# A change to a kernel

A Trainium2 kernel in Tile for eight cores. Each change is traced through the code before it is run; then its result is given, and at the end why.

## The inputs

From the reference program:

~~~python
D_MODEL = 1024
BATCH = 1
SEQ = 1024
DEPTH = 1
N_MEM = 256
D_FF = 2816
D_POOL = 512
POOL_WINDOWS = (2, 4, 8, 16)
N_POOL_GROUPS = len(POOL_WINDOWS)
POOL_GROUP = D_POOL // N_POOL_GROUPS
D_SSM = 256
SSM_GROUP = 16
N_SSM_GROUPS = D_SSM // SSM_GROUP
SSM_STATE = 64
N_XHEADS = 4
XHEAD_DIM = D_MODEL // N_XHEADS
D_IN = D_POOL + D_SSM + 2 * D_MODEL
EPS = 1e-6
kernel_name = "hybrid_pool_s5_gated_encoder_layer"
~~~

The reference program's inputs, by name, type and shape, before any split over the cores:

~~~text
x: bfloat16 [1, 1024, 1024]
mem: bfloat16 [1, 256, 1024]
ffn1_norm: bfloat16 [1, 1024]
ffn1_w_gate: bfloat16 [1, 1024, 2816]
ffn1_w_up: bfloat16 [1, 1024, 2816]
ffn1_w_down: bfloat16 [1, 2816, 1024]
mix_norm: bfloat16 [1, 1024]
w_in: bfloat16 [1, 1024, 2816]
pool_w: bfloat16 [1, 4, 128, 128]
pool_scale: bfloat16 [1, 512]
w_pool_proj: bfloat16 [1, 512, 1024]
ssm_a_re: bfloat16 [1, 2, 16, 64]
ssm_a_im: bfloat16 [1, 2, 16, 64]
ssm_log_dt: bfloat16 [1, 2, 16]
ssm_b_re: bfloat16 [1, 2, 16, 64, 16]
ssm_b_im: bfloat16 [1, 2, 16, 64, 16]
ssm_c_re: bfloat16 [1, 2, 16, 16, 64]
ssm_c_im: bfloat16 [1, 2, 16, 16, 64]
ssm_d: bfloat16 [1, 256]
w_glu_val: bfloat16 [1, 256, 1024]
w_glu_gate: bfloat16 [1, 256, 1024]
w_mix_out: bfloat16 [1, 1024, 1024]
xattn_norm: bfloat16 [1, 1024]
mem_norm: bfloat16 [1, 1024]
w_q: bfloat16 [1, 1024, 1024]
w_kv: bfloat16 [1, 1024, 2048]
w_xo: bfloat16 [1, 1024, 1024]
ffn2_norm: bfloat16 [1, 1024]
ffn2_w_gate: bfloat16 [1, 1024, 2816]
ffn2_w_up: bfloat16 [1, 1024, 2816]
ffn2_w_down: bfloat16 [1, 2816, 1024]
final_norm: bfloat16 [1024]
~~~

## The kernel

This version passes the check below. Parts that the changes do not touch are left out, as marked.

~~~python
import contextlib
import math
import concourse.bass as bass
from concourse import mybir
from concourse.libnrt import ArmIdentity, get_dma_mask_from_physical
from concourse.replica_groups import get_hbm_peer
F32 = mybir.dt.float32
BF16 = mybir.dt.bfloat16
F16 = mybir.dt.float16
AF = mybir.ActivationFunctionType
ALU = mybir.AluOpType
AX = mybir.AxisListType
ALL = [list(range(8))]
C8 = ("core_a", "core_b", "hbm")
P = 128
D = 1024
FF = 1408
FFB = [(0, 512), (512, 512), (1024, 384)]
EPS = 1e-6
WINDOWS = (2, 4, 8, 16)
T = 8
NCH = 128
MAGIC = 12582912.0
SYNC = mybir.DependencyInfo(mybir.DependencyClass.Sync, mybir.DependencyReason.DATA)
# ... lines 25 to 42 left out
def kernel(tc, ins, outs):
    nc = tc.nc
    out = outs[0]
    V, S, G, PE, SY = nc.vector, nc.scalar, nc.gpsimd, nc.tensor, nc.sync
    with tc.sbuf_pool(name="wts", bufs=1) as wp, tc.sbuf_pool(name="cst", bufs=1) as cp, \
# ... lines 48 to 51 left out
        def load(dst, src, depth=2):
            d = SY.dma_start(out=dst, in_=src)
            if len(bulk) >= depth:
                tc.add_manual_dep(d.ins, bulk[-depth].ins.name, SYNC, reason="shallow DMA queue")
            bulk.append(d)
        x_par = op_.tile([P, D], BF16, tag="s1", name="x_par")
        x_own = op_.tile([P, D], BF16, tag="x1", name="x_own")
        spid = SY.partition_id()
        def load_x(t, r):
            SY.dma_start(out=t[:], in_=ins["x"][0, bass.ds(r, P), :].rearrange("(c j) d -> j c d", j=8))
        rows = cp.tile([8, P], BF16, name="rows")
        rowsa = cp.tile([8, P], BF16, name="rowsa")
        rows2 = cp.tile([36, P], BF16, name="rows2")
        load_x(x_par, ((spid + 1) % 2) * P)
        load_x(x_own, (spid % 2) * P)
        def wtile(tag, k, n):
            return wp.tile([P, k, n], BF16, tag=tag, name=f"w_{tag}")
        def wsrc(src):
            return src.rearrange("(k p) n -> p k n", p=P)
        def load_w(tag, src, k, n, depth=2):
            t = wtile(tag, k, n)
            load(t[:], wsrc(src), depth)
            return t
        def load_ffn(pre, tags, ctags, depth, mid=None):
            g, u, d = [], [], []
            for i, (o, n) in enumerate(FFB):
                for l, nm, tag in ((g, "_w_gate", tags[2 * i]), (u, "_w_up", tags[2 * i + 1])):
# ... lines 79 to 90 left out
                    else:
                        l.append(load_w(tag, src, 8, n, depth))
            for i, (k0, kn) in enumerate([(0, 4), (4, 4), (8, 3)]):
                d.append(load_w(ctags[i], ins[pre + "_w_down"][0, k0 * P:(k0 + kn) * P, :], kn, D))
            return g, u, d
        w1 = load_ffn("ffn1", ["A0", "A1", "A2", "A3", "A4", "A5"], ["C0", "C1", "C2"], 4, True)
        for h in range(2):
            S.dma_start(out=rowsa[0:4, h * 64:(h + 1) * 64], in_=ins["ssm_a_re"][0].rearrange("d g p -> (d g) p"))
            S.dma_start(out=rowsa[4:8, h * 64:(h + 1) * 64], in_=ins["ssm_a_im"][0].rearrange("d g p -> (d g) p"))
        pidt = cp.tile([P, 8], F32, name="pidt")
        pidf = cp.tile([P, 1], F32, name="pidf")
        base = cp.tile([P, 1], F32, name="base")
        tcol = kp.tile([P, P], F32, tag="dg", name="tcol")
        tloc = op_.tile([P, P], F32, tag="cg", name="tloc")
        hio = cp.tile([P, 1], mybir.dt.int32, name="hio")
        hi8 = cp.tile([P, 1], mybir.dt.int32, name="hi8")
        hp = cp.tile([P, 1], F32, name="hp")
        h8 = cp.tile([P, 1], F32, name="h8")
        pj, pc = (cp.tile([P, 1], mybir.dt.int32, name=n) for n in ("pj", "pc"))
        pjf, pcf = (cp.tile([P, 1], F32, name=n) for n in ("pjf", "pcf"))
        dloc = kp.tile([P, P], F32, tag="dg", name="dloc")
        htok = cp.tile([P, 1], F32, name="htok")
        dhal = op_.tile([P, P], F32, tag="sgm", name="dhal")
        own = cp.tile([P, 1], F32, name="own")
        own2 = cp.tile([P, 1], F32, name="own2")
        band = cp.tile([P, 4, P], F16, name="band")
        bandh = cp.tile([P, 4, P], F16, name="bandh")
        ptok = cp.tile([P, 1], F32, name="ptok")
        icnt = cp.tile([P, 4], F32, name="icnt")
        ilo = cp.tile([P, 4], F32, name="ilo")
# ... lines 121 to 124 left out
        idf = cp.tile([P, P], F32, name="idf")
        V.memset(idf[:], 0.0)
        onesb = op_.tile([P, 256], BF16, tag="gst", name="onesb")
        V.memset(onesb[:], 1.0)
        nhalf = cp.tile([P, 1], F32, name="nhalf")
        V.memset(nhalf[:], -0.5)
        eps = cp.tile([P, 1], F32, name="eps")
        V.memset(eps[:], EPS)
        onesf = cp.tile([P, P], F32, name="onesf")
# ... lines 134 to 136 left out
        ld = cp.tile([P, 4], BF16, name="ld")
        G.dma_start(out=ld[:], in_=ins["ssm_log_dt"][0].rearrange("d g -> (d g)").partition_broadcast(P))
        idb = cp.tile([P, P], BF16, name="idb")
        V.tensor_copy(out=idb[:], in_=idf[:])
        idh = cp.tile([P, P], F16, name="idh")
        V.tensor_copy(out=idh[:], in_=idf[:])
        b1 = cp.tile([P, 4, 16], BF16, name="b1")
        b2 = cp.tile([P, 4, 16], BF16, name="b2")
        crow = cp.tile([P, P], BF16, name="crow")
        dsk = cp.tile([16, 2], BF16, name="dsk")
        memt = op_.tile([P, 2, D], BF16, tag="m4", name="memt")
# ... lines 148 to 154 left out
        def small_loads():
            for i, n in enumerate(["mix_norm", "xattn_norm", "ffn2_norm", "mem_norm"]):
                G.dma_start(out=rows2[i * 8:(i + 1) * 8, :], in_=ins[n][0, :].rearrange("(k p) -> k p", p=P))
            G.dma_start(out=rows2[32:36, :], in_=ins["pool_scale"][0, :].rearrange("(k p) -> k p", p=P))
            G.dma_start(out=memt[:], in_=ins["mem"][0].rearrange("(m p) d -> p m d", p=P))
            G.dma_start(out=dsk[:], in_=ins["ssm_d"][0, :].rearrange("(g h) -> h g", h=16))
        def tps(dt=BF16):
            return pt.tile([P, 1024], dt, tag="tp", name="tp")
        class two:
            def __init__(self, name):
                self.t = [pp.tile([P, 512], F32, tag="gu", name=name) for _ in range(2)]
            def __getitem__(self, i):
                return self.t[i[1]][(i[0], *i[2:])]
        def bc(ap, n):
            return ap.unsqueeze(2).broadcast_to([ap.shape[0], ap.shape[1], n])
        def mean_square(srcs, name):
            junk = op_.tile([P, D], BF16, tag="junk", name="junk")
            ss = cp.tile([P, 4], F32, name=name + "_ss")
            pre = eps
            for i, src in enumerate(srcs):
                S.activation(out=junk[:, 0:src.shape[1]], in_=src, func=AF.Square, scale=D ** -0.5,
                             accum_out=ss[:, i:i + 1])
                if i + 1 < len(srcs):
                    pre2 = cp.tile([P, 1], F32, name=f"{name}_pre{i}")
# ... lines 179 to 181 left out
            ms = cp.tile([P, 1], F32, name=name + "_ms")
            V.tensor_tensor(out=ms[:], in0=ss[:, n:n + 1], in1=pre[:], op=ALU.add)
            return ms
        def rstd(srcs, name):
            ms = mean_square(srcs, name)
            r = cp.tile([P, 1], F32, name=name + "_r")
            G.tensor_tensor(out=r[:], in0=ms[:], in1=nhalf[:], op=ALU.pow)
            return r
        def transpose_gain(src, gain, dst, acts=False):
            ps = tps(src.dtype)
            ident = idh if src.dtype == F16 else idb
            for k in range(8):
                PE.transpose(ps[:, k * P:(k + 1) * P], src[:, k * P:(k + 1) * P], ident[:])
            for h in range(2):
                pv = ps[:].rearrange("p (k t) -> p k t", k=8)[:, 4 * h:4 * h + 4, :]
                o = dst[:, 4 * h:4 * h + 4, :]
                if gain is None:
                    (S.copy if acts and h else V.tensor_copy)(out=o, in_=pv)
                else:
                    V.tensor_tensor(out=o, in0=pv, in1=bc(gain[:, 4 * h:4 * h + 4], P), op=ALU.mult)
        def keep_warm(bank, n):
            for _ in range(n):
                PE.matmul(bank, lhsT=idh[:], rhs=band[:].rearrange("p g t -> p (g t)"), start=True, stop=True)
        def tr_half(src, h, gain, dst, act=False):
            tp = tps(src.dtype)
            ident = idh if src.dtype == F16 else idb
            for k in range(4):
                PE.transpose(tp[:, k * P:(k + 1) * P], src[:, (4 * h + k) * P:(4 * h + k + 1) * P], ident[:])
            pv = tp[:, 0:512].rearrange("p (k t) -> p k t", k=4)
            o = dst[:, 4 * h:4 * h + 4, :]
            if gain is None:
                (S.copy if act else V.tensor_copy)(out=o, in_=pv)
            elif act:
                for k in range(4):
                    S.activation(out=o[:, k, :], in_=pv[:, k, :], func=AF.Copy, scale=gain[:, 4 * h + k:4 * h + k + 1])
            else:
                V.tensor_tensor(out=o, in0=pv, in1=bc(gain[:, 4 * h:4 * h + 4], P), op=ALU.mult)
        def pump(gen, budget):
            while budget > 0:
                cost = next(gen, "stop")
                if cost == "stop":
                    return
                budget -= cost
        class Ffn:
            def __init__(self, w, pump):
                self.w, self.late, self.pump = w, [], pump
            def unit(self, b, hT, r, hidT, mid=None, ps=None):
                o, n = FFB[b]
# ... lines 230 to 235 left out
                if mid:
                    mid()
                if self.pump:
                    self.pump()
                self.up(b, ps, r, self.gate(b, ps, r), hidT)
            def gate(self, b, ps, r):
                n = FFB[b][1]
                sg = kp.tile([P, 512], F32, tag="sg", name="sg")
                S.activation(out=sg[:, 0:n], in_=ps[:, 0, 0:n], func=AF.Silu, scale=r)
                return sg
            def up(self, b, ps, r, sg, hidT):
                o, n = FFB[b]
                hid = kp.tile([P, 512], BF16, tag="hid", name="hid")
                V.scalar_tensor_tensor(out=hid[:, 0:n], in0=ps[:, 1, 0:n], scalar=r, in1=sg[:, 0:n],
                                       op0=ALU.mult, op1=ALU.mult)
                self.late.append((o, n, hid, hidT))
            def flush(self):
                for o, n, hid, hidT in self.late:
                    tp = tps()
                    for i in range(n // P):
                        PE.transpose(tp[:, i * P:(i + 1) * P], hid[:, i * P:(i + 1) * P], idb[:])
                    (S.copy if self.pump else V.tensor_copy)(
                        out=hidT[:, o // P:(o + n) // P, :], in_=tp[:, 0:n].rearrange("p (k t) -> p k t", t=P))
                self.late = []
        def ffn_down(w, hidT, js=(0, 1), ps=None, mid=None, late=None):
            ps = ps or two("dn")
            for j in js:
                for kk in range(11):
                    if late and j == 0 and kk == 8:
                        late()
                    PE.matmul(ps[:, j, :], lhsT=hidT[:, kk, :], rhs=w[2][kk // 4][:, kk % 4, j * 512:(j + 1) * 512],
                              start=(kk == 0), stop=(kk == 10))
                if mid:
                    mid(j, ps)
            return ps
        rcv1 = op_.tile([P, D], BF16, name="rcv1")
        rcv2 = op_.tile([P, D], BF16, name="rcv2")
        pkr = op_.tile([P, 1026], BF16, name="pkr")
        kT = op_.tile([P, 8, 256], F16, name="kT")
        vv = op_.tile([P, 2, 8, P], BF16, name="vv")
        X = op_.tile([P, 2, 8, 16], BF16, name="X")
        halo = op_.tile([P, 512], F16, name="halo")
        yT = op_.tile([P, 2, 8, 16], BF16, name="yT")
        cc = body.enter_context(tc.collective(
            replica_groups=ALL, shared_outs=[t[:] for t in (rcv1, rcv2, pkr, kT, vv, X, halo, yT)], sems=7))
        sem_p1, sem_kv, sem_x, sem_h, sem_y, sem_p2, sem_p3 = cc.sems
        def pair_send(dst, src, sem):
            for arm in tc.SwitchCoreId([mybir.EngineType.Pool], n=128):
                peer = get_hbm_peer(arm.pa)
                cc.remote_dma(dst, src, remote_sem=sem, pid=peer.peer_pid, routing_id=peer.peer_routing_id,
                              dma_engine_mask=peer.peer_dma_mask)
        def pair_wait(dst, sem):
            cc.wait_inc(sem, 16, acquire=[dst])
        chip = [ArmIdentity(k, n=128) for k in range(128)]
        def to_first(cg, parts, before_last):
            done = cg.sems[len(parts)]
            for arm in tc.SwitchCoreId([mybir.EngineType.Pool], n=128):
                peers = chip[int(arm) // 8 * 8:int(arm) // 8 * 8 + 8]
                (first,) = [a for a in peers if a.logical % 8 == 0]
                mask = {a.logical % 8: get_dma_mask_from_physical(int(a), int(first)) for a in peers}
                rank = arm.logical % 8
                if rank:
                    for i, (dst, src, sem) in enumerate(parts):
                        if i + 1 == len(parts):
                            before_last()
                        cg.remote_dma(dst[:, rank], src, remote_sem=sem, pid=first.pa.pnc, local_sem=done,
                                      routing_id=first.pa.rid, dma_engine_mask=mask[rank])
                    cg.wait_inc(done, len(parts) * bin(mask[rank]).count("1"), block_collective=True,
                                acquire_for_writing=[src for _, src, _ in parts])
                else:
                    cg.wait_entry_barrier(synchronizes=[dst for dst, _, _ in parts])
                    before_last()
                    for dst, _, sem in parts:
                        cg.wait_inc(sem, sum(bin(mask[r]).count("1") for r in range(1, 8)), acquire=[dst])
        cols = cp.tile([P, 8], F32, name="cols")
        colsa = cp.tile([P, 8], F32, name="colsa")
        a_re, a_im = colsa[:, 0:4], colsa[:, 4:8]
        def small_rows(dst, src):
            gps = tps()
            PE.transpose(gps[:, 0:8], src[:], idb[0:8, 0:8])
            V.tensor_copy(out=dst[:], in_=gps[:, 0:8])
        warm = pp.tile([P, 512], F32, tag="gu", name="warm")
        for _ in range(22):
            PE.matmul(warm[:, 0:256], lhsT=onesb[:, 0:P], rhs=onesb[:], start=True, stop=True)
        V.tensor_copy(out=pidf[:], in_=pidt[:, bass.ds(V.partition_id(), 1)])
        V.tensor_scalar_mul(out=base[:], in0=pidf[:], scalar1=128.0)
        V.tensor_scalar(out=hi8[:], in0=hio[:], scalar1=7, scalar2=None, op0=ALU.bitwise_and)
        V.tensor_copy(out=hp[:], in_=hio[:])
        V.tensor_copy(out=h8[:], in_=hi8[:])
        V.tensor_scalar(out=pj[:], in0=hio[:], scalar1=4, scalar2=None, op0=ALU.logical_shift_right)
        V.tensor_scalar(out=pc[:], in0=hio[:], scalar1=15, scalar2=None, op0=ALU.bitwise_and)
        V.tensor_copy(out=pjf[:], in_=pj[:])
        V.tensor_copy(out=pcf[:], in_=pc[:])
        V.scalar_tensor_tensor(out=pjf[:], in0=pcf[:], scalar=8.0, in1=pjf[:], op0=ALU.mult, op1=ALU.add)
        V.tensor_scalar_mul(out=htok[:], in0=hp[:], scalar1=16.0)
        V.scalar_tensor_tensor(out=htok[:], in0=h8[:], scalar=-15.0, in1=htok[:], op0=ALU.mult, op1=ALU.add)
        V.tensor_scalar(out=htok[64:128], in0=htok[64:128], scalar1=-904.0, scalar2=None, op0=ALU.add)
        V.tensor_tensor(out=own[:], in0=htok[:], in1=base[:], op=ALU.subtract)
        V.tensor_scalar(out=own2[:], in0=own[:], scalar1=0.0, scalar2=None, op0=ALU.is_ge)
        V.tensor_scalar(out=own[:], in0=own[:], scalar1=128.0, scalar2=None, op0=ALU.is_lt)
        V.tensor_tensor(out=own[:], in0=own[:], in1=own2[:], op=ALU.mult)
        V.tensor_scalar_mul(out=own[:], in0=own[:], scalar1=1.0e6)
        small_rows(cols, rows)
        xs = {"p": x_par, "o": x_own}
        xT = {n: op_.tile([P, 8, P], F16, tag="xT" + n, name="xT" + n) for n in "po"}
        for n in "po":
            transpose_gain(xs[n], cols, xT[n])
        r0 = {n: rstd([xs[n][:]], "r0" + n) for n in "po"}
        small_rows(colsa, rowsa)
        hid1 = {n: op_.tile([P, 11, P], BF16, tag="hidT" + n, name="hidT" + n) for n in "po"}
        st = {}
        def ssm_tables():
            def tmp(shape, tag):
                return kp.tile(shape, F32, tag=tag, name=tag)
            def small(name, shape=(P, 4)):
                return cp.tile(list(shape), F32, name=name)
            iot = cp.tile([P, 129], F32, name="iot")
            G.iota(iot[:], pattern=[[1, 129]], base=0, channel_multiplier=0, allow_small_or_imprecise_dtypes=True)
            yield 0.00
            dt = small("dt")
            S.activation(out=dt[:], in_=ld[:], func=AF.Exp)
            yield 0.00
            zr = small("zr")
            V.tensor_tensor(out=zr[:], in0=dt[:], in1=a_re, op=ALU.mult)
            yield 0.12
            tht = small("tht")
            V.tensor_tensor(out=tht[:], in0=dt[:], in1=a_im, op=ALU.mult)
            yield 0.12
            mg = cp.tile([P, 4, 9], F32, name="mg")
            i9 = iot[:, 0:9].unsqueeze(1).broadcast_to([P, 4, 9])
            V.tensor_tensor(out=mg[:], in0=i9, in1=bc(zr[:], 9), op=ALU.mult)
            yield 0.12
            S.activation(out=mg[:], in_=mg[:], func=AF.Exp)
            yield 0.00
            th = small("th")
            S.activation(out=th[:], in_=zr[:], func=AF.Tanh, scale=0.5)
            yield 0.00
            f1 = small("f1")
            V.tensor_scalar_mul(out=f1[:], in0=tht[:], scalar1=1.0 / (2 * math.pi))
            yield 0.12
            def reduce_turns(x, t):
                V.tensor_scalar(out=t, in0=x, scalar1=MAGIC, scalar2=MAGIC, op0=ALU.add, op1=ALU.subtract)
                V.tensor_tensor(out=x, in0=x, in1=t, op=ALU.subtract)
            rt = small("rt")
            reduce_turns(f1[:], rt[:])
            yield 0.12
            def sincos(ang, sn, cs, t):
                S.activation(out=sn, in_=ang, func=AF.Sin, scale=2 * math.pi)
                V.tensor_scalar(out=ang, in0=ang, scalar1=0.25, scalar2=None, op0=ALU.add)
                reduce_turns(ang, t)
                S.activation(out=cs, in_=ang, func=AF.Sin, scale=2 * math.pi)
            ang = cp.tile([P, 4, 9], F32, name="ang")
            V.tensor_tensor(out=ang[:], in0=i9, in1=bc(f1[:], 9), op=ALU.mult)
            yield 0.12
            at = cp.tile([P, 4, 9], F32, name="at")
            reduce_turns(ang[:], at[:])
            yield 0.12
            f8 = small("f8")
            V.tensor_copy(out=f8[:], in_=ang[:, :, 8])
            yield 0.12
            sn = cp.tile([P, 4, 9], F32, name="sn")
            cs = cp.tile([P, 4, 9], F32, name="cs")
            sincos(ang[:], sn[:], cs[:], at[:])
            yield 0.12
            sh = small("sh")
            S.activation(out=sh[:], in_=f1[:], func=AF.Sin, scale=math.pi)
            yield 0.00
            em1 = small("em1")
            V.scalar_tensor_tensor(out=em1[:], in0=mg[:, :, 1], scalar=1.0, in1=th[:], op0=ALU.add, op1=ALU.mult)
            yield 0.12
            nr = small("nr")
            V.tensor_tensor(out=nr[:], in0=em1[:], in1=cs[:, :, 1], op=ALU.mult)
            yield 0.12
            V.tensor_tensor(out=sh[:], in0=sh[:], in1=sh[:], op=ALU.mult)
            yield 0.12
            V.scalar_tensor_tensor(out=nr[:], in0=sh[:], scalar=-2.0, in1=nr[:], op0=ALU.mult, op1=ALU.add)
            yield 0.12
            Ar = cp.tile([P, 4, 9], F32, name="Ar")
            Ai = cp.tile([P, 4, 9], F32, name="Ai")
            V.tensor_tensor(out=Ar[:], in0=mg[:], in1=cs[:], op=ALU.mult)
            yield 0.12
            V.tensor_tensor(out=Ai[:], in0=mg[:], in1=sn[:], op=ALU.mult)
            yield 0.12
            den, t0, t1 = small("den"), small("t0"), small("t1")
            V.tensor_tensor(out=t0[:], in0=a_re, in1=a_re, op=ALU.mult)
            yield 0.12
            V.tensor_tensor(out=t1[:], in0=a_im, in1=a_im, op=ALU.mult)
            yield 0.12
            V.tensor_tensor(out=den[:], in0=t0[:], in1=t1[:], op=ALU.add)
            yield 0.12
            V.reciprocal(out=den[:], in_=den[:])
            yield 0.12
            qr, qi = small("qr"), small("qi")
            V.tensor_tensor(out=t0[:], in0=nr[:], in1=a_re, op=ALU.mult)
            yield 0.12
            V.tensor_tensor(out=t1[:], in0=Ai[:, :, 1], in1=a_im, op=ALU.mult)
            yield 0.12
            V.tensor_tensor(out=t0[:], in0=t0[:], in1=t1[:], op=ALU.add)
            yield 0.12
            V.tensor_tensor(out=qr[:], in0=t0[:], in1=den[:], op=ALU.mult)
            yield 0.12
            V.tensor_tensor(out=t0[:], in0=Ai[:, :, 1], in1=a_re, op=ALU.mult)
# ... lines 438 to 444 left out
            sg1 = cp.tile([P, 1], F32, name="sg1")
# ... lines 446 to 449 left out
            u2 = cp.tile([P, 4, 16], F32, name="u2")
            V.tensor_scalar(out=u2[:], in0=b2[:], scalar1=sg1[:], scalar2=None, op0=ALU.mult)
            yield 0.12
            v1 = cp.tile([P, 4, 16], F32, name="v1")
            v2 = cp.tile([P, 4, 16], F32, name="v2")
            t64 = cp.tile([P, 4, 16], F32, name="t64")
            t64b = cp.tile([P, 4, 16], F32, name="t64b")
            V.tensor_tensor(out=t64[:], in0=b1[:], in1=bc(qr[:], 16), op=ALU.mult)
            yield 0.12
            V.tensor_tensor(out=t64b[:], in0=u2[:], in1=bc(qi[:], 16), op=ALU.mult)
            yield 0.12
            V.tensor_tensor(out=v1[:], in0=t64[:], in1=t64b[:], op=ALU.add)
            yield 0.12
            V.tensor_tensor(out=t64[:], in0=u2[:], in1=bc(qr[:], 16), op=ALU.mult)
            yield 0.12
            V.tensor_tensor(out=t64b[:], in0=b1[:], in1=bc(qi[:], 16), op=ALU.mult)
            yield 0.12
            V.tensor_tensor(out=v2[:], in0=t64[:], in1=t64b[:], op=ALU.subtract)
            yield 0.12
            v1b = cp.tile([P, 4, 16], BF16, name="v1b")
            V.tensor_copy(out=v1b[:], in_=v1[:])
            yield 0.12
            cps = tps()
            PE.transpose(cps[:, 0:P], crow[:], idb[:])
            yield 0.00
            cT = cp.tile([P, 2, 4, 16], F32, name="cT")
            V.tensor_copy(out=cT[:].rearrange("p a s h -> p (a s h)"), in_=cps[:, 0:P])
            yield 0.35
            k1 = cp.tile([P, 4, 16], F32, name="k1")
            k2 = cp.tile([P, 4, 16], F32, name="k2")
# ... lines 480 to 483 left out
            V.tensor_scalar_mul(out=k2[0:64], in0=cT[0:64, 1], scalar1=-1.0)
            yield 0.12
            V.tensor_scalar_mul(out=k2[64:128], in0=cT[64:128, 0], scalar1=-1.0)
            yield 0.12
            def outer(dst, m, nE, pa, xa, pb, xb, sub, eng):
                n_ = "g" if eng is G else "v"
                a = kp.tile([P, 9, 16], F32, tag="oa" + n_, name="oa")
                b = kp.tile([P, 9, 16], F32, tag="ob" + n_, name="ob")
                bh = lambda z: z.unsqueeze(2).broadcast_to([P, nE, 16])
                be = lambda z: z.unsqueeze(1).broadcast_to([P, nE, 16])
                eng.tensor_tensor(out=a[:, 0:nE, :], in0=bh(pa), in1=be(xa), op=ALU.mult)
                eng.tensor_tensor(out=b[:, 0:nE, :], in0=bh(pb), in1=be(xb), op=ALU.mult)
                eng.tensor_tensor(out=dst, in0=a[:, 0:nE, :], in1=b[:, 0:nE, :], op=ALU.subtract if sub else ALU.add)
            bx = cp.tile([P, 4, P], BF16, name="bx")
            bs = cp.tile([P, 4, P], BF16, name="bs")
            w1x = cp.tile([P, 4, 9, 16], BF16, name="w1x")
            w2x = cp.tile([P, 4, 8, 16], BF16, name="w2x")
            bxT = op_.tile([P, 4, 8, 16], BF16, tag="sgm", name="bxT")
            bsT = op_.tile([P, 4, 8, 16], BF16, tag="cg", name="bsT")
            for s in range(4):
                fwd = s < 2
                eb = (lambda z: z[:, 7::-1]) if fwd else (lambda z: z[:, 0:8])
                ec = (lambda z: z[:, 1:9]) if fwd else (lambda z: z[:, 8:0:-1])
                ar, ai = Ar[:, s, :], Ai[:, s, :]
                outer(bxT[:, s], P, 8, eb(ar), v1[:, s], eb(ai), v2[:, s], False, V)
                yield 0.62
                outer(bsT[:, s], P, 8, eb(ai), v1[:, s], eb(ar), v2[:, s], True, G)
                yield 0.00
                outer(w1x[:, s], P, 9, ar, k1[:, s], ai, k2[:, s], False, V)
                yield 0.62
                outer(w2x[:, s], P, 8, ec(ar), k2[:, s], ec(ai), k1[:, s], True, G)
                yield 0.00
            w1r = cp.tile([P, 2, 8, 16], BF16, name="w1r")
            for g in range(2):
                V.tensor_copy(out=w1r[:, g], in_=w1x[:, 2 + g, 8:0:-1, :])
                yield 0.12
            rang = op_.tile([P, 4, 129], F32, tag="pk", name="rang")
            rtmp = op_.tile([P, 4, 129], F32, tag="gst", name="rtmp")
            rsn = cp.tile([P, 4, 129], F32, name="rsn")
            rcs = cp.tile([P, 4, 129], F32, name="rcs")
            for s in range(4):
                V.tensor_scalar(out=rang[:, s, :], in0=iot[:], scalar1=f8[:, s:s + 1], scalar2=None, op0=ALU.mult)
                yield 0.35
            reduce_turns(rang[:], rtmp[:])
            yield 0.35
            sincos(rang[:], rsn[:], rcs[:], rtmp[:])
            yield 0.35
            sm = cp.tile([P, 4, 129], F32, name="sm")
            G.memset(sm[:], 0.0)
            yield 0.00
            for s in range(4):
                G.tensor_scalar(out=sm[:, s, 1:129], in0=sm[:, s, 1:129], scalar1=mg[:, s, 8:9], scalar2=None, op0=ALU.add)
                yield 0.00
            yield "stop"
            for src, dst in ((bxT, bx), (bsT, bs)):
                tp = tps()
                for s in range(4):
                    PE.transpose(tp[:, s * P:(s + 1) * P], src[:, s].rearrange("p j h -> p (j h)"), idb[:])
                    yield 0.35
                V.tensor_copy(out=dst[:].rearrange("p s m -> p (s m)"), in_=tp[:, 0:512])
                yield 0.35
            kk = cp.tile([16, 2, 15, 16], BF16, name="kk")
            kkf = op_.tile([16, 2, 2, 8, 16], F32, tag="gst", name="kkf")
            for g in range(2):
                kps = two("kps")
                for d in range(2):
                    s = d * 2 + g
                    PE.matmul(kps[0:16, d, 0:P], lhsT=v1b[:, s, :], rhs=w1x[:, s, 0:8, :].rearrange("p j h -> p (j h)"),
                              start=True, stop=True)
                    yield 0.35
                for d in range(2):
                    V.tensor_copy(out=kkf[:, g, d].rearrange("p j h -> p (j h)"), in_=kps[0:16, d, 0:P])
                    yield 0.35
                V.tensor_copy(out=kk[:, g, 8:15, :], in_=kkf[:, g, 0, 1:8, :])
                yield 0.35
                V.tensor_copy(out=kk[:, g, 0:7, :], in_=kkf[:, g, 1, 7:0:-1, :])
                yield 0.35
                z0 = cp.tile([16, 16], F32, name=f"z0{g}")
                V.tensor_tensor(out=z0[:], in0=kkf[:, g, 0, 0, :], in1=kkf[:, g, 1, 0, :], op=ALU.add)
                yield 0.35
                dskf = cp.tile([16, 1], F32, name=f"dskf{g}")
                V.tensor_copy(out=dskf[:], in_=dsk[:, g:g + 1])
                yield 0.12
                V.scalar_tensor_tensor(out=kk[:, g, 7, :], in0=idf[0:16, 0:16], scalar=dskf[:], in1=z0[:],
                                       op0=ALU.mult, op1=ALU.add)
                yield 0.12
            m0 = cp.tile([P, 2, P], BF16, name="m0")
            for i in range(8):
                G.dma_start(out=m0[i * 16:(i + 1) * 16, :, :],
                            in_=kk[:, :, 7 - i:15 - i, :].rearrange("p g j h -> p g (j h)"))
                yield 0.00
            st.update(locals())
        tabs = ssm_tables()
        pump(tabs, 0.8)
        cols2 = cp.tile([P, 36], F32, name="cols2")
        g_mix, g_xat, g_ffn2, g_mem = (cols2[:, 8 * i:8 * i + 8] for i in range(4))
        pscale = cols2[:, 32:36]
        mns = []
        def mem_norm():
            for m in range(2):
                rm = rstd([memt[:, m, :]], f"rm{m}")
                mns.append((rm, op_.tile([P, D], F16, tag=("hb", "hB")[m], name="mn")))
        def mem_scale():
            for m in range(2):
                S.activation(out=mns[m][1][:], in_=memt[:, m, :], func=AF.Copy, scale=mns[m][0][:])
        def small_cols():
            gps2 = tps()
            PE.transpose(gps2[:, 0:36], rows2[:], idb[0:36, 0:36])
            V.tensor_copy(out=cols2[:], in_=gps2[:, 0:36])
        ffn = Ffn(w1, lambda: pump(tabs, 3.3))
        def bands():
            G.tensor_scalar(out=tcol[:], in0=tloc[:], scalar1=base[:], scalar2=None, op0=ALU.add)
            G.tensor_scalar(out=dloc[:], in0=tloc[:], scalar1=pjf[:], scalar2=-0.5, op0=ALU.subtract, op1=ALU.add)
            G.tensor_scalar(out=dhal[:], in0=tcol[:], scalar1=htok[:], scalar2=-0.5, op0=ALU.subtract, op1=ALU.add)
            G.tensor_tensor(out=dhal[:], in0=dhal[:], in1=dhal[:], op=ALU.mult)
            G.tensor_scalar(out=dhal[:], in0=dhal[:], scalar1=own[:], scalar2=None, op0=ALU.add)
            G.tensor_tensor(out=dloc[:], in0=dloc[:], in1=dloc[:], op=ALU.mult)
            for g, w in enumerate(WINDOWS):
                half2 = ((w - 1) / 2) ** 2
                G.tensor_scalar(out=band[:, g, :], in0=dloc[:], scalar1=half2, scalar2=None, op0=ALU.is_le)
                G.tensor_scalar(out=bandh[:, g, :], in0=dhal[:], scalar1=half2, scalar2=None, op0=ALU.is_le)
        small_loads()
        first = {n: two("gu") for n in "po"}
        for i in range(2):
            for k0 in (0, 4):
                for n in "po":
                    for k in range(k0, k0 + 4):
                        PE.matmul(first[n][:, i, :], lhsT=xT[n][:, k, :], rhs=w1[i][0][:, k, :], start=(k == 0), stop=(k == 7))
        bands()
        sg1 = {n: ffn.gate(0, first[n], r0[n][:]) for n in "po"}
        pump(tabs, 2.8)
        for n in "po":
            ffn.up(0, first[n], r0[n][:], sg1[n], hid1[n])
        V.tensor_tensor(out=ptok[:], in0=pjf[:], in1=base[:], op=ALU.add)
        for g, w in enumerate(WINDOWS):
            V.tensor_scalar(out=icnt[:, g:g + 1], in0=ptok[:], scalar1=float(w // 2), scalar2=1024.0, op0=ALU.add, op1=ALU.min)
            V.tensor_scalar(out=ilo[:, g:g + 1], in0=ptok[:], scalar1=float(-(w // 2)), scalar2=0.0, op0=ALU.add, op1=ALU.max)
        V.tensor_tensor(out=icnt[:], in0=icnt[:], in1=ilo[:], op=ALU.subtract)
        V.reciprocal(out=icnt[:], in_=icnt[:])
        ffn.pump = lambda: pump(tabs, 1.6)
        wkv = op_.tile([P, 2, 8, P], BF16, tag="hA", name="wkv")
        wk, wv = wkv[:, 0], wkv[:, 1]
        kvv = wsrc(ins["w_kv"][0])
        win = ins["w_in"][0]
        w_s = load_w("B0", win[:, 512:768], 8, 256)
        load(wk, kvv[:, :, bass.ds(spid * P, P)])
        load(wv, kvv[:, :, bass.ds(spid * P + D, P)])
        w_p = load_w("B1", win[:, 0:512], 8, 512)
        w_g = [load_w("B%d" % (2 + i), win[:, 768 + 512 * i:1280 + 512 * i], 8, 512) for i in range(4)]
        w_pool = wp.tile([P, 4, P], BF16, name="w_pool")
        load(w_pool[:], ins["pool_w"][0].rearrange("g c d -> c g d"))
        w_gl = wp.tile([P, 4, D], BF16, tag="A0", name="w_gl")
        w_gv, w_gg = w_gl[:, 0:2, :], w_gl[:, 2:4, :]
        for t, n in ((w_gg, "w_glu_gate"), (w_gv, "w_glu_val")):
            v = ins[n][0].rearrange("(r g h) n -> g r h n", g=2, h=16)
            for g in range(2):
                load(t[:, g, :], v[g], 3)
        w_pp = wtile("A1", 4, D)
        load(w_pp[:], wsrc(ins["w_pool_proj"][0]))
        memT = op_.tile([P, 8, 2, P], F16, tag="hs", name="memT")
        ffn.unit(1, xT["p"], r0["p"][:], hid1["p"])
        mem_norm()
        ffn.unit(1, xT["o"], r0["o"][:], hid1["o"], small_cols)
        mem_scale()
        ffn.unit(2, xT["p"], r0["p"][:], hid1["p"])
        transpose_gain(mns[0][1], g_mem, memT[:, :, 0, :])
        ffn.unit(2, xT["o"], r0["o"][:], hid1["o"])
        transpose_gain(mns[1][1], g_mem, memT[:, :, 1, :])
        w_sp = op_.tile([P, 2, 8, P], BF16, tag="hB", name="w_sp")
        for g in range(2):
            G.tensor_copy(out=w_sp[:, g].rearrange("p k (s h) -> p k s h", h=16),
                          in_=w_s[:].rearrange("p k (s g h) -> p g k s h", g=2, h=16)[:, g])
        snd = op_.tile([P, D], BF16, tag="s1", name="snd1")
        def evac_send(j, ps):
            S.copy(out=snd[:, j * 512:(j + 1) * 512], in_=ps[:, j, :])
        pump(tabs, 100)
        ffn_down(w1, hid1["p"], mid=evac_send)
        pair_send(rcv1[:], snd[:], sem_p1)
        ffn.flush()
        pump(tabs, 100)
        kps2 = two("kvps")
        for k in range(8):
            PE.matmul(kps2[:, 0, 0:256], lhsT=wk[:, k, :], rhs=memT[:, k].rearrange("p m t -> p (m t)"),
                      start=(k == 0), stop=(k == 7))
        for m in range(2):
            for k in range(8):
                PE.matmul(kps2[:, 1, m * P:(m + 1) * P], lhsT=memT[:, k, m, :], rhs=wv[:, k, :],
                          start=(k == 0), stop=(k == 7))
        kT_my = op_.tile([P, 256], F16, tag="cg", name="kT_my")
        v_my = op_.tile([P, 2, P], BF16, tag="sgm", name="v_my")
        S.copy(out=kT_my[:], in_=kps2[:, 0, 0:256])
        S.copy(out=v_my[:].rearrange("p m c -> p (m c)"), in_=kps2[:, 1, 0:256])
        inc_kv = cc.remote_dma_broadcast_einops(kT[:], kT_my[:], remote_sem=sem_kv, repeat="R p f -> S p R f")
        inc_kv += cc.remote_dma_broadcast_einops(vv[:], v_my[:], remote_sem=sem_kv, repeat="R p m c -> S p m R c")
        pair_wait(rcv1[:], sem_p1)
        for _ in tabs:
            pass
        bx, bs, w1x, w1r, w2x, m0, rcs, rsn, sm = (st[n] for n in "bx bs w1x w1r w2x m0 rcs rsn sm".split())
        h1 = op_.tile([P, D], F32, tag="hA", name="h1")
        hs = op_.tile([P, D], F32, tag="hs", name="hs1")
        h1b = op_.tile([P, D], BF16, tag="hb", name="h1b")
        H = [slice(0, 512), slice(512, 1024)]
        def combine(w, hidT, rcv, res, hs, dst, dstb, gain=None, dT=None):
            for c in H:
                V.scalar_tensor_tensor(out=hs[:, c], in0=rcv[:, c], scalar=0.5, in1=res[:, c], op0=ALU.mult, op1=ALU.add)
            def mid(j, ps):
                V.scalar_tensor_tensor(out=(dst if dstb is None else dstb)[:, H[j]], in0=ps[:, j, :], scalar=0.5, in1=hs[:, H[j]],
                                       op0=ALU.mult, op1=ALU.add)
                if dstb is not None and j == 1:
                    tr_half(dstb, 0, gain, dT)
            ps = ffn_down(w, hidT, mid=mid)
            if dstb is None:
                return
            tr_half(dstb, 1, gain, dT)
            def exact():
                for j in range(2):
                    V.scalar_tensor_tensor(out=dst[:, H[j]], in0=ps[:, j, :], scalar=0.5, in1=hs[:, H[j]], op0=ALU.mult, op1=ALU.add)
            return exact
        h1T = op_.tile([P, 8, P], F16, tag="xTo", name="h1T")
# ... lines 703 to 707 left out
        dg = kp.tile([P, P], F32, tag="dg", name="dg")
        V.tensor_scalar(out=dg[:], in0=idf[:], scalar1=r1[:], scalar2=None, op0=ALU.mult)
        sps = two("sps")
        for k0 in (0, 4):
            for g in range(2):
                for k in range(k0, k0 + 4):
                    PE.matmul(sps[:, g, 0:P], lhsT=w_sp[:, g, k, :], rhs=h1T[:, k, :], start=(k == 0), stop=(k == 7))
        pps = pt.tile([P, 512], F32, tag="tp", name="pps")
        for k in range(4):
            PE.matmul(pps[:], lhsT=h1T[:, k, :], rhs=w_p[:, k, :], start=(k == 0), stop=(k == 7))
        rb_ps = pt.tile([P, 512], F32, tag="tp", name="rb_ps")
        PE.matmul(rb_ps[:, 0:P], lhsT=onesf[:], rhs=dg[:], start=True, stop=True)
        rb = cp.tile([P, P], F32, name="rb")
        V.tensor_copy(out=rb[:], in_=rb_ps[:, 0:P])
        sT = op_.tile([P, 2, 8, 16], BF16, tag="sT", name="sT")
# ... lines 723 to 731 left out
        pb = op_.tile([P, 512], F16, name="pb")
        V.tensor_scalar(out=pb[:], in0=pps[:], scalar1=r1[:], scalar2=None, op0=ALU.mult)
        h1_exact()
        rh = cp.tile([P, 1], F32, name="rh")
        V.tensor_scalar_mul(out=rh[:], in0=r1[:], scalar1=0.5)
# ... lines 737 to 739 left out
        tg = op_.tile([P, 4, 512], F16, tag="m4", name="tg")
        gps = {}
        def gate(i, half):
            if half == 0:
                gps[i] = pp.tile([P, 512], F32, tag="gu", name="gps")
            for k in range(4 * half, 4 * half + 4):
                PE.matmul(gps[i][:], lhsT=h1T[:, k, :], rhs=w_g[i][:, k, :], start=(k == 0), stop=(k == 7))
            if half == 1:
                S.activation(out=tg[:, i, :], in_=gps[i][:], func=AF.Tanh, scale=rh[:])
# ... lines 749 to 758 left out
        pA = op_.tile([P, 4, P], F32, tag="hs", name="pA")
        pB = op_.tile([P, 4, 129], F32, tag="pk", name="pB")
        V.memset(pB[:, :, 0:1], 0.0)
        V.tensor_tensor(out=pA[:], in0=ss_ps[:, 0, :].rearrange("p (s c) -> p s c", s=4), in1=rcs[:, :, 1:129], op=ALU.mult)
        V.tensor_tensor(out=pB[:, :, 1:129], in0=ss_ps[:, 1, :].rearrange("p (s c) -> p s c", s=4), in1=rsn[:, :, 1:129], op=ALU.mult)
        V.tensor_tensor(out=pB[:, :, 1:129], in0=pB[:, :, 1:129], in1=pA[:], op=ALU.add)
        gst = op_.tile([P, 4, 129], F32, tag="gst", name="gst")
        V.tensor_tensor_scan(out=gst[:].rearrange("p s c -> p (s c)"), data0=sm[:].rearrange("p s c -> p (s c)"),
                             data1=pB[:].rearrange("p s c -> p (s c)"), initial=0.0, op0=ALU.mult, op1=ALU.add)
        cg = op_.tile([P, 4, P], BF16, tag="cg", name="cg")
        sgm = op_.tile([P, 4, P], BF16, tag="sgm", name="sgm")
        V.tensor_tensor(out=cg[:], in0=gst[:, :, 0:P], in1=rcs[:, :, 0:P], op=ALU.mult)
        V.tensor_tensor(out=sgm[:], in0=gst[:, :, 0:P], in1=rsn[:, :, 0:P], op=ALU.mult)
# ... lines 772 to 775 left out
        yps = pt.tile([P, 512], F32, tag="tp", name="yps")
# ... lines 777 to 785 left out
        yg = op_.tile([P, 2, 8, 16], BF16, tag="sT", name="yg")
# ... lines 787 to 793 left out
        qps = pt.tile([P, 512], F32, tag="tp", name="qps")
# ... lines 795 to 798 left out
        pmean = op_.tile([P, 512], F16, tag="cg", name="pmean")
# ... lines 800 to 804 left out
        pooled = op_.tile([P, 4, P], F16, tag="x1", name="pooled")
        tpp = tps(F16)
        for g in range(4):
            PE.transpose(tpp[:, g * P:(g + 1) * P], pmean[:, g * P:(g + 1) * P], idh[:])
        V.tensor_copy(out=pooled[:].rearrange("p g t -> p (g t)"), in_=tpp[:, 0:512])
        mps = pt.tile([P, 512], F32, tag="tp", name="mps")
        for g in range(4):
            PE.matmul(mps[:, g * P:(g + 1) * P], lhsT=w_pool[:, g, :], rhs=pooled[:, g, :], start=True, stop=True)
        mixT = op_.tile([P, 4, P], F16, tag="x1", name="mixT")
        phalf = cp.tile([P, 4], F32, name="phalf")
        V.tensor_scalar_mul(out=phalf[:], in0=pscale, scalar1=0.5)
        V.tensor_tensor(out=mixT[:], in0=mps[:].rearrange("p (g t) -> p g t", g=4), in1=bc(phalf[:], P), op=ALU.mult)
        for i in (2, 3):
            V.tensor_scalar(out=tg[:, i, :], in0=tg[:, i, :], scalar1=0.25, scalar2=0.25, op0=ALU.mult, op1=ALU.add)
        m1 = op_.tile([P, D], F16, tag="hs", name="m1")
        mer = op_.tile([P, D], F16, tag="hb", name="mer")
        merT = op_.tile([P, 8, P], F16, tag="xTp", name="merT")
        yl = [yT[:, g].rearrange("p j c -> p (j c)") for g in range(2)]
        zps = [pt.tile([P, 512], F32, tag="tp", name="zps") for _ in range(2)]
        glu = [two("glu") for _ in range(2)]
        tq = []
        for j in range(2):
# ... lines 827 to 831 left out
            tt = kp.tile([P, 512], F16, tag="hid", name="tt")
            S.activation(out=tt[:], in_=glu[j][:, 0, :], func=AF.Tanh, scale=0.5)
            V.scalar_tensor_tensor(out=tt[:], in0=tt[:], scalar=1.0, in1=tg[:, 2 + j, :], op0=ALU.add, op1=ALU.mult)
            vg = kp.tile([P, 512], F16, tag="sg", name="vg")
# ... lines 836 to 838 left out
        h2 = op_.tile([P, D], F32, tag="hB", name="h2")
        h2b = op_.tile([P, D], BF16, tag="s1", name="h2b")
        h2T = op_.tile([P, 8, P], F16, tag="xTo", name="h2T")
        mo = two("mo")
        def mix(h, j):
            for k in range(4 * h, 4 * h + 4):
                PE.matmul(mo[:, j, :], lhsT=merT[:, k, :], rhs=w_mo[j][:, k, :], start=(k == 0), stop=(k == 7))
        keep_warm(mo[:, 1, :], 2)
        tr_half(mer, 0, None, merT, act=True)
        keep_warm(mo[:, 1, :], 2)
        mix(0, 0)
        tr_half(mer, 1, None, merT, act=True)
        mix(0, 1)
        mix(1, 0)
        mix(1, 1)
        for j in range(2):
            V.tensor_tensor(out=h2b[:, H[j]], in0=mo[:, j, :], in1=h1[:, H[j]], op=ALU.add)
            tr_half(h2b, j, g_xat, h2T, act=(j == 0))
        for j in range(2):
            V.tensor_tensor(out=h2[:, H[j]], in0=mo[:, j, :], in1=h1[:, H[j]], op=ALU.add)
        w2 = load_ffn("ffn2", ["B1", "B2", "B3", "B4", "B5", "A0"], ["C0", "C1", "C2"], 2)
        r2 = rstd([h2b[:, c] for c in H], "r2")
        r2s = cp.tile([P, 1], F32, name="r2s")
        V.tensor_scalar_mul(out=r2s[:], in0=r2[:], scalar1=1.0 / 16.0)
        qT = op_.tile([P, 8, P], F16, tag="hs", name="qT")
        qp, sc = two("qp"), two("sc")
        scv = [z[:].rearrange("p (b m) -> p b m", b=2) for z in sc.t]
        mx, nb, sume = (cp.tile([P, 4], F32, name=n) for n in ("mx", "nb", "sume"))
        pr = op_.tile([P, 4, 256], BF16, tag="hb", name="pr")
        prf = pr[:].rearrange("p h m -> p (h m)")
        prT = op_.tile([P, 8, P], BF16, tag="xTp", name="prT")
        oT = op_.tile([P, 8, P], BF16, tag="xTo", name="oT")
        def q_block(m, ks=range(8)):
            for k in ks:
                PE.matmul(qp[:, m // 4, (m % 4) * P:(m % 4 + 1) * P], lhsT=w_q[m // 4][:, k, (m % 4) * P:(m % 4 + 1) * P],
                          rhs=h2T[:, k, :], start=(k == 0), stop=(k == 7))
        def q_evac(a):
            V.tensor_copy(out=qT[:, 4 * a:4 * a + 4, :].rearrange("p k t -> p (k t)"), in_=qp[:, a, :])
        def scores(a):
            q2 = slice(2 * a, 2 * a + 2)
            for h in (2 * a, 2 * a + 1):
                for i in range(2):
                    PE.matmul(sc[:, a, (h % 2) * 256:(h % 2 + 1) * 256], lhsT=qT[:, 2 * h + i, :], rhs=kT[:, 2 * h + i, :],
                              start=(i == 0), stop=(i == 1))
            V.tensor_reduce(out=mx[:, q2], in_=scv[a], axis=AX.X, op=ALU.max)
            V.tensor_scalar(out=nb[:, q2], in0=mx[:, q2], scalar1=r2s[:], scalar2=-1.0, op0=ALU.mult, op1=ALU.mult)
            for h in (2 * a, 2 * a + 1):
                S.activation(out=pr[:, h, :], in_=scv[a][:, h % 2, :], func=AF.Exp, scale=r2s[:], bias=nb[:, h:h + 1],
                             accum_out=sume[:, h:h + 1])
        def norm(a):
            q2 = slice(2 * a, 2 * a + 2)
            V.reciprocal(out=sume[:, q2], in_=sume[:, q2])
            for h in (2 * a, 2 * a + 1):
                V.tensor_scalar(out=pr[:, h, :], in0=pr[:, h, :], scalar1=sume[:, h:h + 1], scalar2=None, op0=ALU.mult)
        def values(a):
            ops = pp.tile([P, 512], F32, tag="gu", name="ops")
            for j in range(4):
                for m in range(2):
                    PE.matmul(ops[:, j * P:(j + 1) * P], lhsT=vv[:, m, 4 * a + j, :], rhs=prT[:, 4 * a + (j // 2) * 2 + m, :],
                              start=(m == 0), stop=(m == 1))
            V.tensor_copy(out=oT[:, 4 * a:4 * a + 4, :].rearrange("p k t -> p (k t)"), in_=ops[:])
        xo = None
        def project(a, j):
            for k in range(4 * a, 4 * a + 4):
                PE.matmul(xo[:, j, :], lhsT=oT[:, k, :], rhs=w_xo[j][:, k, :], start=(k == 0), stop=(k == 7))
# ... lines 904 to 913 left out
        scores(1)
        tr_half(prf, 0, None, prT)
        keep_warm(qp[:, 0, :], 3)
        values(0)
# ... lines 918 to 920 left out
        project(0, 0)
        tr_half(prf, 1, None, prT, act=True)
        project(0, 1)
        values(1)
# ... lines 925 to 927 left out
        h3 = op_.tile([P, D], F32, tag="hA", name="h3")
        h3b = op_.tile([P, D], BF16, tag="s1", name="h3b")
        pk = op_.tile([P, 1026], BF16, tag="pk", name="pk")
        h3T = pk[:, 0:1024].rearrange("p (k t) -> p k t", k=8)
        for j in range(2):
            V.tensor_tensor(out=h3b[:, H[j]], in0=xo[:, j, :], in1=h2[:, H[j]], op=ALU.add)
            tr_half(h3b, j, g_ffn2, h3T, act=(j == 0))
        for j in range(2):
            V.tensor_tensor(out=h3[:, H[j]], in0=xo[:, j, :], in1=h2[:, H[j]], op=ALU.add)
        r3 = rstd([h3b[:, c] for c in H], "r3")
        V.tensor_copy(out=pk[:, 1024:1025], in_=r3[:])
        V.tensor_tensor(out=pk[:, 1025:1026], in0=r3[:], in1=pk[:, 1024:1025], op=ALU.subtract)
        pair_send(pkr[:], pk[:], sem_p2)
        pair_wait(pkr[:], sem_p2)
        hid2 = {n: op_.tile([P, 11, P], BF16, tag="hidT" + n, name="hidT2" + n) for n in "po"}
        fgain = op_.tile([P, D], BF16, tag="xTp", name="fgain")
        S.dma_start(out=fgain[:], in_=ins["final_norm"][:].partition_broadcast(P))
        ffn = Ffn(w2, None)
        ps = two("gu")
        for k0 in (0, 4):
            for i in range(2):
                for k in range(k0, k0 + 4):
                    PE.matmul(ps[:, i, :], lhsT=h3T[:, k, :], rhs=w2[i][0][:, k, :], start=(k == 0), stop=(k == 7))
        for b in range(2):
            ffn.unit(b, h3T, r3[:], hid2["o"], ps=None if b else ps)
        rp3 = cp.tile([P, 1], F32, name="rp3")
        V.tensor_tensor(out=rp3[:], in0=pkr[:, 1024:1025], in1=pkr[:, 1025:1026], op=ALU.add)
        pT = pkr[:, 0:1024].rearrange("p (k t) -> p k t", k=8)
        for b in range(3):
            ffn.unit(b, pT, rp3[:], hid2["p"])
            if b == 0:
                ev = [wp.tile([P, 8, 512], BF16, tag="B%d" % (1 + j), name=f"ev{j}") for j in range(2)]
                rv = cp.tile([P, 8, 1], F32, name="rv")
# ... lines 961 to 965 left out
        snd = op_.tile([P, D], BF16, tag="s1", name="snd2")
# ... lines 967 to 972 left out
        h4 = op_.tile([P, D], F32, tag="hB", name="h4")
        hs = op_.tile([P, D], F32, tag="hs", name="hs2")
        hg = op_.tile([P, D], BF16, tag="hb", name="hg")
# ... lines 976 to 978 left out
        for i, c in enumerate(cuts):
            ps = pp.tile([P, 512], F32, tag="gu", name="dn")[:, 0:c.stop - c.start]
# ... lines 981 to 985 left out
        r4 = cp.tile([P, 1], F32, name="r4")
# ... lines 987 to 989 left out
        rows = [op_.tile([P, D], BF16, tag=("x1", "s1", "xTo", "hs", "hA", "pk", "hB", "junk")[r], name="o") for r in range(8)]
# ... lines 991 to 1002 left out
~~~

## The check

Each version is built for the chip and then run in the instruction-level simulator with its race detector on. The run must end, and the outputs must be finite and agree with the reference within bounds. A version can fail by a data race, a semaphore race, a deadlock, NaN or inf, wrong values, a read of memory that it has not written, or a refusal by the build. The simulator fills memory that was never written with NaN and refuses most reads of bytes that still belong to an earlier tile. Tile gives a tile its slot at its first write; tiles of one tag take their slots in the order in which the code first writes them, while other ready work may be reordered; a deadlock over slots is found when the kernel is built.

## Change 1, to the kernel above

~~~diff
--- before.py
+++ after.py
@@ -338,10 +338,10 @@
         small_rows(cols, rows)
         xs = {"p": x_par, "o": x_own}
         xT = {n: op_.tile([P, 8, P], F16, tag="xT" + n, name="xT" + n) for n in "po"}
-        for n in "po":
-            transpose_gain(xs[n], cols, xT[n])
+        for h in range(2):
+            for n in "po":
+                tr_half(xs[n], h, cols, xT[n])
         r0 = {n: rstd([xs[n][:]], "r0" + n) for n in "po"}
-        small_rows(colsa, rowsa)
         hid1 = {n: op_.tile([P, 11, P], BF16, tag="hidT" + n, name="hidT" + n) for n in "po"}
         st = {}
         def ssm_tables():
@@ -605,6 +605,8 @@
         small_loads()
         first = {n: two("gu") for n in "po"}
         for i in range(2):
+            if i:
+                small_rows(colsa, rowsa)
             for k0 in (0, 4):
                 for n in "po":
                     for k in range(k0, k0 + 4):
~~~

### Trace

1. The diff, in order.
   - Hunk 1a: two calls `transpose_gain(xs[n], cols, xT[n])` become four calls `tr_half(xs[n], h, cols, xT[n])`, with h outer and n inner. It touches PSUM tag "tp", `x_par`, `x_own`, `cols`, `xTp` and `xTo`.
   - Hunk 1b: `small_rows(colsa, rowsa)` leaves its place after `r0`. It touched one "tp" tile, `rowsa` and `colsa`.
   - Hunk 2: the same call is placed inside `for i in range(2)` of the first FFN matmuls, under `if i:`. So it runs once, between the groups of i=0 and those of i=1.

2. Hunk 1a, coverage. `tr_half` transposes columns `(4 * h + k) * P` for k = 0..3. At h=0 that is 0..511 and at h=1 it is 512..1023, each into `tp[:, 0:512]`. The destination is `dst[:, 4 * h:4 * h + 4, :]`, so the four calls p0, o0, p1, o1 fill blocks 0..3 and 4..7 of both tiles. Is any block of `xT` missed? No: 2 halves × 4 blocks = 8 for each name.

3. Hunk 1a, operands. `x_par` is BF16, so `idb` is the identity and the tile is BF16 [P, 1024], which is 2 KiB, one bank. With act=False and a gain, the evacuation is `V.tensor_tensor(out=o, in0=pv, in1=bc(gain[:, 4 * h:4 * h + 4], P), op=ALU.mult)`. It has one PSUM input and one SBUF input, which VectorE may take. `cols` is [P, 8], so the slices 0:4 and 4:8 fit, and `small_rows(cols, rows)` still stands above. Only the first 512 columns of each "tp" tile are read, the same ones the four transposes wrote. Each "tp" tile is dead after its single evacuation, so four tiles in place of two only rotate slots. This closes.

4. Hunk 2, PSUM. At i=1 the call writes `gps[:, 0:8]` in a "tp" tile, while `first[n][:, 0, :]` lives in "gu" tiles. Could the transpose disturb an open accumulation? The groups of i=0 end with `stop=(k == 7)` in the k0=4 trip, and those of i=1 have not started. The Trainium skill's PSUM page gives the clearing of written-bits per bank, and the "tp" bank is a different one from the "gu" banks. Nothing is disturbed.

5. Hunk 1b, consumers of `colsa`. `a_re, a_im = colsa[:, 0:4], colsa[:, 4:8]` are views of the tile. Their only printed writer is `V.tensor_copy(out=dst[:], in_=gps[:, 0:8])` in `small_rows(colsa, rowsa)`. The readers in the generator are `V.tensor_tensor(out=zr[:], in0=dt[:], in1=a_re, op=ALU.mult)`, the `tht` line with `a_im`, and later the `t0`, `t1` and `den` lines.

6. When is the first reader traced? After `tabs = ssm_tables()` comes `pump(tabs, 0.8)`, well before `first = {...}`. By hand:
   - iota costs 0.00 and leaves 0.80; `dt` costs 0.00 and leaves 0.80.
   - `zr` costs 0.12 and leaves 0.68; `tht` leaves 0.56; `mg` leaves 0.44.
   - The two activations cost 0.00; `f1` leaves 0.32; `rt` 0.20; `ang` 0.08; `at` -0.04, where the pump stops.

   So both `zr` and `tht` are issued during this pump.

7. Does another write to `colsa` stand between its `cp.tile` and that pump? The printed span runs without a gap from `cols = cp.tile` through `yield 0.12` after `tht` and on to the pump call, apart from generator lines 438 to 444 and later gaps past where this pump stops. It holds no other writer. The left-out part of `mean_square` works on `ss` and `pre`; its unseen lines are not needed here.

8. Could the framework hold `zr` until the later copy? Dependencies are derived from accesses in traced order. The read of `a_re` comes first and the write at i=1 comes after it, so the relation is write-after-read: the copy waits for the reads, never the reverse. When `zr` reads `colsa[:, 0:4]`, nothing has written these bytes under that name, and the tile has not even had the first write that gives it a slot. This is independent of schedule.

9. Remaining readers. `t0`, `t1` and `den` run in `pump(tabs, 2.8)` after the loop and see proper values, but `zr`, `tht` and everything derived from them (`mg`, `f1`, `ang`) were already issued on unwritten bytes.

10. Ranking. The split transposes and the transpose between matmul groups hold. The read of `colsa` by `zr` and `tht` before its first write is certain on every schedule and comes early. NaN spreading into the tables would be its consequence, met later. A refusal at build for the missing slot is a lesser possibility. The forecast is a failure on a read of memory that was never written.

Verdict before the run: it reads memory that it has not written, or goes out of bounds (chance of passing: 3 in 100).

### Result

The version read memory that it had not written, or went out of bounds.

~~~text
concourse.bass_interp.WorkerFailure: Worker process crashed during simulation: 1 (exit code 1), 2 (exit code 1), 3 (exit code 1), 4 (exit code 1), 5 (exit code 1), 6 (exit code 1), 7 (exit code 1), 8 (exit code 1)
Worker 1 raised RuntimeError: Attempt to read data for sbuf tensor colsa_222 (id: 65) accessed memory that's uninitialized
(The other workers' errors are in this exception's `raised`, and on stderr.)
~~~

## Trying a fix

Steps 6 to 8 found this fault. The message's sbuf tensor `colsa_222` is the tile `colsa`, read through `a_re` and `a_im` during `pump(tabs, 0.8)`; the uninitialized memory is its unwritten bytes. All eight workers, 1 to 8, run that code. The pump must follow `small_rows(colsa, rowsa)`.

~~~diff
--- before.py
+++ after.py
@@ -575,5 +575,4 @@
             st.update(locals())
         tabs = ssm_tables()
-        pump(tabs, 0.8)
         cols2 = cp.tile([P, 36], F32, name="cols2")
         g_mix, g_xat, g_ffn2, g_mem = (cols2[:, 8 * i:8 * i + 8] for i in range(4))
@@ -608,4 +607,5 @@
             if i:
                 small_rows(colsa, rowsa)
+                pump(tabs, 0.8)
             for k0 in (0, 4):
                 for n in "po":
~~~

Every table step now follows the copy into `colsa`, and the delayed transpose and the split halves stay. The moved pump has the same budget and still stops after `at`, so later pumps resume at the same step. Its steps take no rotating tag and no PSUM tile. The remaining risk is the changed order against `small_loads()` and the gates, or a fault hidden behind the crash. Neither looks likely, since no moved step shares a buffer with them. Chance of passing: 92 in 100.

The patched version passed the check.

The run confirms the order: with `pump(tabs, 0.8)` behind `small_rows(colsa, rowsa)` the check passes, and no second fault shows; the patched version was not run on a chip. This cures the fault. It gives up tracing the first table steps ahead of the first matmuls. For `iota` and `dt`, which do not read `colsa`, "Every table step now follows the copy" holds in traced order only; the steps that read `colsa` wait for the copy. By the code, calling `small_rows(colsa, rowsa)` just before the old pump would also do (not run), but it would take back the placement between the matmul groups.

## Why change 1 failed

Dependencies follow traced order, by the language's tracking: a write traced later waits for the earlier read and never supplies it. Before the change, `small_rows(colsa, rowsa)` stood ahead of `tabs = ssm_tables()`, so any step of the generator found the tile written. A chip would be harmed too (not run): by the code, `mg` and the angles would be computed from whatever bytes lay there.

The trace in hindsight. The forecast was right. Step 6 decided it: its recount, ending at -0.04 after `at`, is correct, and steps 5 and 8 give the sole printed writer and the direction of the dependency.

Step 9 overstates once: "everything derived from them (`mg`, `f1`, `ang`) were already issued". `f8`, `sn`, `cs`, `em1`, `Ar` and `Ai` also derive from them and come only in the later `pump(tabs, 2.8)`; the cause is untouched. Its "see proper values" holds for `colsa` only: the later `t0` and `t1` lines also take `nr` and `Ai`, which derive from `zr` and `tht`. Step 5 also counts the `den` line among the readers of `colsa`; that line reads only `t0` and `t1`, which changes nothing in the forecast.

The result settles the doubt in step 10: the build made a program, and the simulator stopped at the read. Steps 2 to 4 closed the split transposes and the transpose between matmul groups as sound. The patched version keeps both as the change wrote them and passes, which agrees with those steps. The deciding steps rest on no left-out line.

To carry over. When a change moves a helper that fills a tile later, find every read of that tile that is now traced before the moved write. Where a generator holds the reads, add up the budgets of the calls that advance it before that write.
